# A change to a kernel

A Trainium2 kernel in Tile for eight cores. Each change is traced through the code before it is run; then its result is given, and at the end why.

## The inputs

From the reference program:

~~~python
D_MODEL = 1024
BATCH = 1
SEQ = 512
DEPTH = 1
GRID_W = 64
CTX_LEN = 256
N_HEADS = 8
QK_NOPE_DIM = 64
QK_ROPE_DIM = 32
V_HEAD_DIM = 64
Q_LORA_RANK = 384
KV_LORA_RANK = 256
ROPE_THETA = 10000.0
CONV_DIM = 512
CONV_WIDTH = 3
D_FF = 2816
Q_BLOCK = 128
EPS = 1e-6
ATTN_DIM = N_HEADS * V_HEAD_DIM
KV_END = KV_LORA_RANK
KR_END = KV_END + QK_ROPE_DIM
Q_END = KR_END + Q_LORA_RANK
CX_END = Q_END + CONV_DIM
CB_END = CX_END + CONV_DIM
CC_END = CB_END + CONV_DIM
GA_END = CC_END + D_MODEL
GC_END = GA_END + D_MODEL
IN_COLS = GC_END
kernel_name = 'hybrid_mla_shortconv_convffn_dit_block'
_drawn_inputs = setup_float32
def setup_float32(seed: int = 0) -> dict:
    key = jax.random.key(0)
    ks = jax.random.split(key, 24)
    L, D = DEPTH, D_MODEL
    def nrm(k, shape, fan_in, gain=1.0):
        return jax.random.normal(k, shape, jnp.float32) * (gain * fan_in ** -0.5)
    def norm_gain(k, shape):
        return 1.0 + 0.05 * jax.random.normal(k, shape, jnp.float32)
    def bias(k, shape):
        return 0.02 * jax.random.normal(k, shape, jnp.float32)
    return {
        'x': jax.random.normal(ks[0], (BATCH, SEQ, D), jnp.float32),
        'c': jax.random.normal(ks[1], (BATCH, D), jnp.float32),
        'ctx': jax.random.normal(ks[2], (BATCH, CTX_LEN, D), jnp.float32),
        'c_ctx': jax.random.normal(ks[3], (D,), jnp.float32),
        'w_ada': nrm(ks[4], (L, D, 6 * D), D, 0.5),
        'b_ada': bias(ks[5], (L, 6 * D)),
        'norm1_g': norm_gain(ks[6], (L, D)),
        'w_in': nrm(ks[7], (L, D, IN_COLS), D),
        'q_norm_g': norm_gain(ks[8], (L, Q_LORA_RANK)),
        'kv_norm_g': norm_gain(ks[9], (L, KV_LORA_RANK)),
        'w_uq': nrm(ks[10], (L, Q_LORA_RANK, N_HEADS * (QK_NOPE_DIM + QK_ROPE_DIM)), Q_LORA_RANK),
        'w_ukv': nrm(ks[11], (L, KV_LORA_RANK, N_HEADS * (QK_NOPE_DIM + V_HEAD_DIM)), KV_LORA_RANK),
        'conv_w': nrm(ks[12], (L, CONV_WIDTH, CONV_DIM), CONV_WIDTH),
        'conv_b': bias(ks[13], (L, CONV_DIM)),
        'w_attn_out': nrm(ks[14], (L, ATTN_DIM, D), ATTN_DIM),
        'w_conv_out': nrm(ks[15], (L, CONV_DIM, D), CONV_DIM),
        'w_o': nrm(ks[16], (L, D, D), D),
        'norm2_g': norm_gain(ks[17], (L, D)),
        'w_up': nrm(ks[18], (L, D, 2 * D_FF), D),
        'ffn_conv_w': nrm(ks[19], (L, CONV_WIDTH, 2 * D_FF), CONV_WIDTH),
        'ffn_conv_b': bias(ks[20], (L, 2 * D_FF)),
        'w_down': nrm(ks[21], (L, D_FF, D), D_FF),
        'final_g': norm_gain(ks[22], (D,)),
    }
def setup_float32(seed=0):
    import zlib
    import numpy as np
    out = dict(_drawn_inputs(seed))
    spreads = {}
    factors = {'ctx': 8.0,
     'c_ctx': 4.159,
     'norm1_g': 3.045,
     'q_norm_g': 8.0,
     'kv_norm_g': 8.0,
     'w_uq': 4.16,
     'conv_b': 26.147,
     'norm2_g': 3.579,
     'ffn_conv_b': 8.0}
    for name, (base, spread) in spreads.items():
        noise = np.random.default_rng([zlib.crc32(name.encode()), seed]).standard_normal(out[name].shape)
        drawn = base * np.exp(spread * noise) if base else spread * noise
        out[name] = __import__('jax').numpy.asarray(drawn.astype(out[name].dtype))
    for name, factor in factors.items():
        out[name] = (out[name] * factor).astype(out[name].dtype)
    return out
def setup_inputs():
    return {k: jnp.asarray(v).astype(jnp.bfloat16) for k, v in setup_float32(0).items()}
~~~

## The kernel

This version passes the check below. Lines that stand in the diff are not repeated here, as marked.

~~~python
import contextlib
import numpy as np
import ml_dtypes
from concourse import bass, mybir
AF = mybir.ActivationFunctionType
ALU = mybir.AluOpType
AX = mybir.AxisListType
BF = mybir.dt.bfloat16
F32 = mybir.dt.float32
R8 = ("core_a", "core_b", "hbm")
GROUPS = [list(range(8))]
EPS = 1e-6
def input_shard_spec():
    return {
        "w_ada": (None, R8, None),
        "c": (None, R8),
        "c_ctx": (R8,),
        "ctx": (None, R8, None),
        "conv_w": (None, None, R8),
        "conv_b": (None, R8),
        "w_down": (None, R8, None),
    }
def rope_tables():
    t = np.arange(512)
    inv = 10000.0 ** (-np.arange(0, 16, 2, dtype=np.float64) / 16)
    ang = np.stack([(t // 64)[:, None] * inv, (t % 64)[:, None] * inv], axis=1)
    cos = np.repeat(np.cos(ang)[:, :, None, :], 2, axis=2).reshape(512, 32)
    sin = np.sin(ang)
    sgn = np.stack([-sin, sin], axis=2).reshape(512, 32)
    tab = np.zeros((8, 128, 160))
    for r in range(8):
        own = slice(64 * r, 64 * r + 64)
        tab[r, 0:64, 0:64] = 1.0
        tab[r, 64:96, 0:64] = cos[own].T
        tab[r, 96:128, 0:64] = sgn[own].T
        tab[r, :, 0:64] *= 96 ** -0.5
        tab[r, 0:32, 64:128] = cos[own].T
        tab[r, 32:64, 64:128] = sgn[own].T
        tab[r, 0:32, 128:160] = 1.0
    dup = np.zeros((64, 128))
    for i in range(64):
        dup[i, 64 + i % 32] = 1.0
        dup[i, 96 + i % 32] = 1.0
    return tab.reshape(1024, 160), dup
def kernel(tc, ins, outs):
    nc = tc.nc
    out = outs[0]
    pid = nc.partition_id()
    tab_np, dup_np = rope_tables()
    tab_d = nc.inline_tensor(tab_np.astype(np.float32), name="ropetab")
    dup_d = nc.inline_tensor(dup_np.astype(np.float32), name="krdup")
    id_d = nc.inline_tensor(np.eye(128).astype(ml_dtypes.bfloat16), name="ident")
    V, S, T, G = nc.vector, nc.scalar, nc.tensor, nc.gpsimd
    def after(a, b):
# ... lines 55 to 69 stand in the diff
        def bank(name, dt=F32):
            return pools[0].tile([128, 512 if dt == F32 else 1024], dt, name=name, tag="bank", bufs=pools[1])
        def st(shape, name, dt=BF, **kw):
            return sb.tile(shape, dt, name=name, **kw)
        xr = st([96, 1024], "xr")
        ada = st([128, 6144], "ada", tag="ada")
        ccol = st([128, 2], "ccol")
        ident = st([128, 128], "ident_sb")
        prm = st([80, 128], "prm")
        wmk = st([128, 8, 320], "wmk")
# ... lines 80 to 87 stand in the diff
        cw2 = st([4, 64], "cw2")
        wao = st([128, 4, 1024], "wao")
        wco = st([128, 4, 1024], "wco")
        wo = st([128, 8, 1024], "wo")
        wup = st([128, 8, 704], "wup", tag="fall1")
        wdn = st([128, 3, 1024], "wdn")
        w_in = ins["w_in"][0].rearrange("(k p) f -> p k f", p=128)
        w_up = ins["w_up"][0].rearrange("(k p) f -> p k f", p=128)
        x = ins["x"][0]
        sy = nc.sync.dma_start
        G.dma_start(out=ccol[:, 0:1], in_=ins["c"][:].rearrange("o p -> p o"))
        G.dma_start(out=ccol[:, 1:2], in_=ins["c_ctx"][:].unsqueeze(1))
        sy(out=ada[:, 0:1024], in_=ins["w_ada"][0][:, 0:1024])
        sy(out=xr[0:64], in_=x[bass.ds(pid * 64, 64), :])
        sy(out=xr[64:96], in_=ins["ctx"][0])
        sy(out=ada[:, 1024:2048], in_=ins["w_ada"][0][:, 1024:2048])
        sy(out=ident[:], in_=id_d[:])
        sy(out=prm[0:48], in_=ins["b_ada"].rearrange("o (t f) -> (o t) f", f=128))
        sy(out=prm[48:56], in_=ins["norm1_g"].rearrange("o (t f) -> (o t) f", f=128))
        sy(out=prm[72:75], in_=ins["q_norm_g"].rearrange("o (t f) -> (o t) f", f=128))
        sy(out=prm[75:77], in_=ins["kv_norm_g"].rearrange("o (t f) -> (o t) f", f=128))
# ... lines 109 to 114 stand in the diff
        epst = st([128, 1], "epst", F32)
        zer = st([128, 512], "zer")
        pr = st([64, 514], "pr")
        V.memset(zer[:], 0.0)
        V.memset(ones[:], 1.0)
        V.memset(epst[:], EPS)
        V.memset(pr[:, 0:1], 0.0)
        V.memset(pr[:, 513:514], 0.0)
        wcount = [0]
        def warm(n):
            wcount[0] += 1
            b = bank(f"warm{wcount[0]}")
            for i in range(n):
                T.matmul(b[:], zer[:, 0:128], zer[:], start=True, stop=True)
        warm(9)
        ch = st([128, 2], "ch", F32)
        ce = st([128, 2], "ce", F32)
        scf = st([128, 2], "scf", F32)
        schl = st([128, 2, 2], "schl")
        V.tensor_scalar(ch[:], ccol[:], -1.0, 80.0, ALU.mult, ALU.min)
        S.activation(ce[:], ch[:], AF.Exp)
        table(0, AF.Sqrt)
        V.tensor_scalar(ce[:], ce[:], 1.0, None, ALU.add)
        V.reciprocal(ce[:], ce[:])
# ... lines 139 to 156 stand in the diff
        sy(out=loc[:], in_=tab_d[bass.ds(pid * 128, 128), :])
        sy(out=dup[:], in_=dup_d[:])
        sy(out=wuq[:], in_=ins["w_uq"][0].rearrange("(k p) f -> p k f", p=128))
        sy(out=cw2[0:3], in_=ins["conv_w"][0])
        sy(out=cw2[3:4], in_=ins["conv_b"][:])
        fw = ins["ffn_conv_w"][0]
        fb = ins["ffn_conv_b"]
        for j in range(2):
            sy(out=cw[4 * j:4 * j + 3], in_=fw[:, bass.ds(pid * 352 + 2816 * j, 352)])
            sy(out=cw[4 * j + 3:4 * j + 4], in_=fb[:, bass.ds(pid * 352 + 2816 * j, 352)])
        junk = st([96, 1024], "junk")
        rsx = st([96, 1], "rsx", F32)
        dgh = st([96, 2, 96], "dgh")
        S.activation(junk[:], xr[:], AF.Square, scale=1.0 / 32, accum_out=rsx[:])
        S.activation(rsx[:], rsx[:], AF.Sqrt, bias=epst[0:96])
        V.reciprocal(rsx[:], rsx[:])
        V.tensor_scalar(dgh[:, 0], ident[0:96, 0:96], rsx[:], None, ALU.mult)
        V.scalar_tensor_tensor(dgh[:, 1], ident[0:96, 0:96], rsx[:], dgh[:, 0], ALU.mult, ALU.subtract)
        warm(2)
        xo = bank("xo", BF)
        xoT = st([128, 8, 64], "xoT")
        for k in range(8):
            T.transpose(xo[:, k * 64:(k + 1) * 64], xr[0:64, k * 128:(k + 1) * 128], ident[0:64, 0:64])
        ptx = big("ptx")
        for k in range(8):
            c0 = 512 * (k // 4) + 96 * (k % 4)
            for j in range(2):
                T.matmul(ptx[:, c0:c0 + 96], xr[:, k * 128:(k + 1) * 128], dgh[:, j], start=(j == 0), stop=(j == 1))
        px = [ptx[:, 512 * j:512 * j + 384].rearrange("p (k t) -> p k t", t=96) for j in range(2)]
        xcT = st([128, 8, 32], "xcT", F32)
        for j in range(2):
            S.copy(xcT[:, 4 * j:4 * j + 4], px[j][:, :, 64:96])
        pc = st([128, 80], "pc", F32)
        pt = bank("pt_prm", BF)
# ... lines 191 to 198 stand in the diff
                        pc[:, 0:16].unsqueeze(2).broadcast_to([128, 16, 2]), ALU.add)
        a1 = st([128, 8, 2], "a1", F32)
        V.scalar_tensor_tensor(a1[:], modu[:, 1], 1.0, pc[:, 48:56].unsqueeze(2).broadcast_to([128, 8, 2]), ALU.add, ALU.mult)
        hl = st([128, 8, 96], "hl")
        xnT = st([128, 8, 64], "xnT", F32)
        hct = st([128, 8, 32], "hct", F32)
        for j in range(2):
            sl = slice(4 * j, 4 * j + 4)
            V.tensor_tensor(xnT[:, sl], px[j][:, :, 0:64], a1[:, sl, 0:1].broadcast_to([128, 4, 64]), ALU.mult)
# ... lines 208 to 222 stand in the diff
        for lp, w, c0, m, o0, n in regions:
            for k in range(8):
                T.matmul(lp[0:m, o0:o0 + n], w[:, k, c0:c0 + m], hl[:, k, 0:n], start=(k == 0), stop=(k == 7))
        sqk = st([128, 192], "sqk")
        sqq = st([128, 192], "sqq")
# ... lines 228 to 243 stand in the diff
            T.matmul(sp[:, 0:96], ones[:], sqk[:, 96 * k:96 * k + 96], start=(k == 0), stop=(k == 1))
        for k in range(2):
            T.matmul(sp[0:96, 96:97], sqk[:, 96 * k:96 * k + 96], ones[:, 0:1], start=(k == 0), stop=(k == 1))
        krp = bank("krp")
        T.matmul(krp[:, 0:96], dup[:], krt[:], start=True, stop=True)
        for k in range(3):
            T.matmul(sp2[:, 0:64], ones[:], sqq[:, 64 * k:64 * k + 64], start=(k == 0), stop=(k == 2))
        rsb = st([128, 160], "rsb", F32)
        rst = st([96, 1], "rst", F32)
        krs = st([128, 96], "krs")
        S.activation(rsb[:, 0:96], sp[:, 0:96], AF.Sqrt, bias=epst[:])
        S.activation(rst[:], sp[0:96, 96:97], AF.Sqrt, bias=epst[0:96])
        S.copy(krs[64:128, :], krp[64:128, 0:96])
# ... lines 257 to 269 stand in the diff
        kp = big("kp")
        for h in range(8):
            c0 = 512 * (h // 4) + 96 * (h % 4)
            i = 0
            for cs in (chi, clo):
                for k in range(2):
                    T.matmul(kp[0:64, c0:c0 + 96], wukv[:, k, h * 128:h * 128 + 64], cs[:, 96 * k:96 * k + 96], start=(i == 0), stop=(i == 3))
                    i += 1
        kl = st([64, 8, 96], "kl")
        for j in range(2):
            V.tensor_tensor(kl[:, 4 * j:4 * j + 4, :], kp[0:64, 512 * j:512 * j + 384].rearrange("p (h t) -> p h t", t=96),
                            rsb[0:64, 0:96].unsqueeze(1).broadcast_to([64, 4, 96]), ALU.mult)
        vp = bank("vp")
        for k in range(2):
            T.matmul(vp[0:96, :].rearrange("p (h d) -> p h d", d=64), chi[:, 96 * k:96 * k + 96],
                     wukv[:, k, :].rearrange("p (h d) -> p h d", d=128)[:, :, 64:128], start=(k == 0), stop=(k == 1))
        vl = st([96, 8, 64], "vl")
        S.activation(vl[:].rearrange("p h d -> p (h d)"), vp[0:96, :], AF.Copy, scale=rst[:])
        table(1, AF.Tanh)
        qp = bank("qp")
        for h in range(8):
            i = 0
            for cs in (chi, clo):
                for k in range(3):
                    T.matmul(qp[:, h * 64:h * 64 + 64], wuq2[:, k, h, :], cs[:, 192 + 64 * k:256 + 64 * k], start=(i == 0), stop=(i == 5))
# ... lines 295 to 307 stand in the diff
        wao_d = ins["w_attn_out"][0].rearrange("(k p) f -> p k f", p=128)
        wco_d = ins["w_conv_out"][0].rearrange("(k p) f -> p k f", p=128)
        wo_d = ins["w_o"][0].rearrange("(k p) f -> p k f", p=128)
        def loads(w, d, n):
            for j in range(0, w.shape[1], n):
                chain.append(sy(out=w[:, j:j + n], in_=d[:, j:j + n]))
        loads(wco, wco_d, 1)
        for j in range(2, 6):
            chain.append(sy(out=ada[:, 1024 * j:1024 * j + 1024], in_=ins["w_ada"][0][:, 1024 * j:1024 * j + 1024]))
        loads(wo, wo_d, 1)
        loads(wao, wao_d, 1)
        after(chain[0], dl)
        for i in range(3, len(chain)):
            after(chain[i], chain[i - 3])
        h2 = hall[:].rearrange("p k r t -> p k (r t)")
        sbg = st([64, 512], "sbg")
# ... lines 324 to 331 stand in the diff
                T.matmul(p[0:m, :], w[:, k], h2[:, k, :], start=(k == 0), stop=(k == 7))
            return p
        widths = (128, 128, 96, 128, 128, 96)
        cols = (0, 128, 256, 352, 480, 608)
        pw = bank("pw", BF)
        T.transpose(pw[0:64, 32:36], cw2[:], ident[0:4, 0:4])
        for j in range(3):
# ... lines 339 to 355 stand in the diff
        rsm = st([128, 4], "rsm", F32)
        oT = st([64, 8, 64], "oT")
# ... lines 358 to 365 stand in the diff
            V.reduce_max(nmx[:, t:t + 1], s[:, 0:768], AX.X, negate=True)
            Ps[t] = st([128, 768], "P", tag="P", bufs=3)
            S.activation(Ps[t][:], s[:, 0:768], AF.Exp, bias=nmx[:, t:t + 1], accum_out=sm[:, t:t + 1])
        def xproj(half):
            if half == 0:
                gps["x"] = bank("xp")
            for k in range(4 * half, 4 * half + 4):
                T.matmul(gps["x"][:], wc[:, k, 0:2, :].rearrange("p j f -> p (j f)"), h2[:, k, :], start=(k == 0), stop=(k == 7))
# ... lines 374 to 386 stand in the diff
                gps[j] = bank(f"gp{j}")
            for k in range(4 * half, 4 * half + 4):
                T.matmul(gps[j][:], wg[:, k, j, :], h2[:, k, :], start=(k == 0), stop=(k == 7))
            if half:
                S.activation(gt[:, j, :], gps[j][:], AF.Tanh, scale=0.5)
        def diag(t):
            V.reciprocal(rsm[:, t:t + 1], sm[:, t:t + 1])
# ... lines 394 to 419 stand in the diff
        take(0)
        zmul()
# ... lines 422 to 455 stand in the diff
            chain.append(sy(out=wup[:, :, 352 * j:352 * j + 352], in_=w_up[:, :, bass.ds(pid * 352 + 2816 * j, 352)]))
        chain.append(sy(out=wdn[:, 0:2, :], in_=ins["w_down"][0][0:256].rearrange("(k p) f -> p k f", p=128)))
        chain.append(sy(out=wdn[0:96, 2, :], in_=ins["w_down"][0][256:352]))
        after(chain[0], lo)
# ... lines 460 to 472 stand in the diff
            for k in range(4):
                T.matmul(yc[:, m * 64:m * 64 + 64], wco[:, k, m * 128:(m + 1) * 128], zall[:, 2 * k, :], start=(k == 0), stop=(k == 3))
        t2 = st([128, 8, 64], "t2")
        V.scalar_tensor_tensor(t2[:], g16[:, 8:16], 1.0, yc[:].rearrange("p (m t) -> p m t", t=64), ALU.add, ALU.mult)
        S.copy(paired(oall)[64:128, :, 0], paired(oall)[0:64, :, 1])
        ya = [bank("ya0"), bank("ya1")]
        t1 = st([128, 8, 64], "t1")
        for j in range(2):
            for m in range(4 * j, 4 * j + 4):
                for k in range(4):
                    T.matmul(ya[j][:, (m % 4) * 64:(m % 4) * 64 + 64], wao[:, k, m * 128:(m + 1) * 128], oall[:, 2 * k, :], start=(k == 0), stop=(k == 3))
            sl = slice(4 * j, 4 * j + 4)
# ... lines 485 to 491 stand in the diff
        wp = [bank("wp0"), bank("wp1")]
        for j in range(2):
            for m in range(4 * j, 4 * j + 4):
                for k in range(8):
                    T.matmul(wp[j][:, (m % 4) * 64:(m % 4) * 64 + 64], wo[:, k, m * 128:(m + 1) * 128], t1[:, k, :], start=(k == 0), stop=(k == 7))
            sl = slice(4 * j, 4 * j + 4)
# ... lines 498 to 504 stand in the diff
        warm(12)
        rs2 = st([128, 64], "rs2", F32)
        S.activation(rs2[:], ssp[:, 0:64], AF.Sqrt, bias=epst[:])
# ... lines 508 to 519 stand in the diff
        ups = {}
        def up_part(i, j, kh):
            w, c0 = widths[i], cols[i + 3 * j]
            if kh == 0:
                ups[i, j] = bank(f"up{i}_{j}")
            for k in range(4):
                T.matmul(ups[i, j][0:w, :], wup[:, 4 * kh + k, c0:c0 + w],
                         hfa[kh][:, k].rearrange("p r t -> p (r t)"), start=(kh == 0 and k == 0), stop=(kh == 1 and k == 3))
        upad = st([96, 514], "upad")
# ... lines 529 to 557 stand in the diff
            for k in ks:
                w = widths[k]
                T.matmul(dps[c][:], wdn[0:w, k, c * 128:(c + 1) * 128], act[0:w, k, :], start=(k == 0), stop=(k == 2))
        up_part(0, 1, 0)
# ... lines 562 to 588 stand in the diff
                S.activation(part[:, c, :], dps[c][:], AF.Copy, scale=modl[:, 24 + c:25 + c])
# ... lines 590 to 597 stand in the diff
        nsp = bank("nsp")
        fps = [bank("fp0"), bank("fp1")]
        for hh in range(2):
            for q in (2 * hh, 2 * hh + 1):
                o0 = 128 * (q % 2)
                for r in range(8):
                    T.matmul(fps[hh][:, o0:o0 + 128], ident[:], rv[q][:, r].rearrange("p c t -> p (c t)"), start=(r == 0), stop=(r == 7))
            xs = x2[:, hh * 4:hh * 4 + 4, :]
            V.tensor_tensor(xs.rearrange("p c t -> p (c t)"), fps[hh][:, 0:256], x1T[:, hh * 4:hh * 4 + 4, :].rearrange("p c t -> p (c t)"), ALU.add)
            S.activation(sq2[:, hh * 4:hh * 4 + 4, :], xs, AF.Square, scale=1.0 / 32)
            V.tensor_tensor(x2b[:, hh * 4:hh * 4 + 4, :], xs, pc[:, 64 + hh * 4:68 + hh * 4].unsqueeze(2).broadcast_to([128, 4, 64]), ALU.mult)
        for c in range(8):
            T.matmul(nsp[0:64, 0:1], sq2[:, c, :], ones[:, 0:1], start=(c == 0), stop=(c == 7))
# ... lines 611 to 623 stand in the diff
~~~

## The check

Each version is built for the chip and then run in the instruction-level simulator with its race detector on. The run must end, and the outputs must be finite and agree with the reference within bounds. A version can fail by a data race, a semaphore race, a deadlock, NaN or inf, wrong values, a read of memory that it has not written, or a refusal by the build. The simulator fills memory that was never written with NaN and refuses most reads of bytes that still belong to an earlier tile. Tile gives a tile its slot at its first write; tiles of one tag take their slots in the order in which the code first writes them, while other ready work may be reordered; a deadlock over slots is found when the kernel is built. The race detector takes semaphore waits and drains, with what follows from them, as order. Queue order serves between TensorE's matmuls and transposes, except in the row-tile case below; on another engine it does not order a compute instruction's write after an earlier compute instruction's read, whatever the distance. It also counts as data races, when nothing orders them, two engines on one PSUM bank and 32-partition quadrant, reads included; two matmuls from different row tiles of one tiling mode into one bank and quadrant; and two Pool instructions in which different Q7 cores both read or both write the same 16 partitions, the cores being counted from each operand's start partition. A wait on an engine's compute instruction covers its earlier compute instructions. Most reads of SBUF or PSUM bytes last written under another tensor's name are refused, padding included.

## Change 1, to the kernel above

~~~diff
--- before.py
+++ after.py
@@ -55,15 +55,18 @@
         tc.add_manual_dep(a.ins, b.ins.name,
                           mybir.DependencyInfo(mybir.DependencyClass.Sync, mybir.DependencyReason.DATA),
                           reason="order of issue")
+    state = {"next": 0}
     def exchange(*parts):
-        dsts = [p[0] for p in parts]
-        with tc.collective(replica_groups=GROUPS, shared_outs=dsts, sems=len(parts)) as cc:
-            incs = [cc.remote_dma_broadcast_einops(d, s, remote_sem=cc.sems[i], **{form: pat})
-                    for i, (d, s, form, pat) in enumerate(parts)]
-            for i, d in enumerate(dsts):
-                cc.wait_inc(cc.sems[i], incs[i], acquire=[d])
+        cc, first = state["cc"], state["next"]
+        state["next"] += len(parts)
+        incs = [cc.remote_dma_broadcast_einops(d, s, remote_sem=cc.sems[first + i], **{form: pat})
+                for i, (d, s, form, pat) in enumerate(parts)]
+        def arrive(which=range(len(parts))):
+            for i in which:
+                cc.wait_inc(cc.sems[first + i], incs[i], acquire=[parts[i][0]])
+        return arrive
     with tc.manual_schedule(engines={mybir.EngineType.SP, mybir.EngineType.PE, mybir.EngineType.DVE, mybir.EngineType.Activation, mybir.EngineType.Pool}), tc.sbuf_pool(name="sb", bufs=1) as sb, \
-            contextlib.ExitStack() as stack:
+            contextlib.ExitStack() as stack, contextlib.ExitStack() as links:
         pools = [stack.enter_context(tc.tile_pool(name="ps", bufs=1, space=bass.MemoryType.PSUM)), 4]
         def big(name, rows=128):
             return pools[0].tile([rows, 1024], F32, name=name, tag="big", bufs=2)
@@ -80,8 +83,8 @@
         wmq = st([128, 8, 384], "wmq")
         loc = st([128, 160], "loc", F32)
         dup = st([64, 128], "dup", F32)
-        wuq = st([128, 3, 768], "wuq", tag="rcv0")
-        wukv = st([128, 2, 1024], "wukv", tag="rcv1")
+        wuq = st([128, 3, 768], "wuq")
+        wukv = st([128, 2, 1024], "wukv")
         wc = st([128, 8, 3, 64], "wc")
         wg = st([128, 8, 2, 128], "wg")
         cw = st([8, 352], "cw")
@@ -109,6 +112,20 @@
         sy(out=prm[56:64], in_=ins["norm2_g"].rearrange("o (t f) -> (o t) f", f=128))
         sy(out=prm[64:72], in_=ins["final_g"].rearrange("(t f) -> t f", f=128))
         dmy = st([1, 8], "dmy", F32)
+        allp_a = st([128, 8, 32], "allp_a", F32)
+        allp_b = st([128, 8, 32], "allp_b", F32)
+        hall = st([128, 8, 8, 64], "hall", tag="fall0")
+        KT = st([128, 8, 96], "KT")
+        qT = st([128, 8, 64], "qT")
+        vv = st([96, 8, 64], "vv")
+        zall = st([128, 8, 64], "zall")
+        gall = st([128, 8, 2, 64], "gall")
+        oall = st([128, 8, 64], "oall")
+        hfa = [st([128, 4, 8, 64], f"hfa{j}") for j in range(2)]
+        rv = [st([128, 8, 2, 64], f"rcv{q}") for q in range(4)]
+        state["cc"] = links.enter_context(tc.collective(
+            replica_groups=GROUPS, sems=16,
+            shared_outs=[t[:] for t in (allp_a, allp_b, hall, KT, qT, vv, zall, gall, oall, *hfa, *rv)]))
         def table(i, func):
             S.activation(dmy[:, i:i + 1], epst[0:1], func)
         ones = st([128, 128], "ones")
@@ -139,18 +156,17 @@
         V.tensor_tensor(scf[:], ce[:], ccol[:], ALU.mult)
         V.tensor_copy(schl[:, 0], scf[:])
         V.tensor_tensor(schl[:, 1], scf[:], schl[:, 0], ALU.subtract)
-        def mod_part(name, t0, n, nv):
+        def mod_part(name, t0, n, nv, allp):
             mp = bank("mp_" + name)
             for t in range(n):
                 for j in range(nv):
                     T.matmul(mp[:, nv * t:nv * t + nv], ada[:, (t0 + t) * 128:(t0 + t + 1) * 128], schl[:, j, 0:nv], start=(j == 0), stop=(j == nv - 1))
             part = st([128, nv * n], "part_" + name, F32)
-            allp = st([128, 8, nv * n], "allp_" + name, F32)
             red = st([128, n, nv], "red_" + name, F32)
             trig = V.tensor_copy(part[:], mp[:, 0:nv * n])
-            exchange((allp[:], part[:], "repeat", "R p f -> S p R f"))
-            return lambda: V.tensor_reduce(red[:].rearrange("p t v -> p (t v)"), allp[:].rearrange("p r f -> p f r"), AX.X, ALU.add), red, trig
-        reduce_a, red, mod_a = mod_part("a", 0, 16, 2)
+            arrive = exchange((allp[:], part[:], "repeat", "R p f -> S p R f"))
+            return arrive, lambda: V.tensor_reduce(red[:].rearrange("p t v -> p (t v)"), allp[:].rearrange("p r f -> p f r"), AX.X, ALU.add), red, trig
+        arrive_a, reduce_a, red, mod_a = mod_part("a", 0, 16, 2, allp_a)
         after(sy(out=wmk[:, :, 0:288], in_=w_in[:, :, 0:288]), mod_a)
         sy(out=wmq[:], in_=w_in[:, :, 288:672])
         sy(out=wukv[:], in_=ins["w_ukv"][0].rearrange("(k p) f -> p k f", p=128))
@@ -191,8 +207,9 @@
         T.transpose(pt[:, 0:77], prm[0:77, :], ident[0:77, 0:77])
         V.tensor_copy(pc[:, 0:77], pt[:, 0:77])
         for h in range(2):
-            G.tensor_copy(wmk[:, :, 288:320].rearrange("p k (a h j) -> p k a h j", a=2, h=2)[:, :, :, h],
-                          wmk[:, :, 256:288].rearrange("p k (a h j) -> p k a h j", a=2, h=2)[:, :, :, 1 - h])
+            S.copy(wmk[:, :, 288:320].rearrange("p k (a h j) -> p k a h j", a=2, h=2)[:, :, :, h],
+                   wmk[:, :, 256:288].rearrange("p k (a h j) -> p k a h j", a=2, h=2)[:, :, :, 1 - h])
+        arrive_a()
         reduce_a()
         modu = st([128, 2, 8, 2], "modu", F32)
         V.tensor_tensor(modu[:].rearrange("p c t v -> p (c t) v"), red[:],
@@ -208,15 +225,14 @@
             G.tensor_tensor(hct[:, sl], xcT[:, sl], a1[:, sl, 1:2].broadcast_to([128, 4, 32]), ALU.mult)
             mh = V.tensor_tensor(hl[:, sl, 0:64], xnT[:, sl], modu[:, 0, sl, 0:1].broadcast_to([128, 4, 64]), ALU.add)
             G.tensor_tensor(hl[:, sl, 64:96], hct[:, sl], modu[:, 0, sl, 1:2].broadcast_to([128, 4, 32]), ALU.add)
-        hall = st([128, 8, 8, 64], "hall", tag="fall0")
-        exchange((hall[:], hl[:, :, 0:64], "repeat", "R p k t -> S p k R t"))
+        hall_in = exchange((hall[:], hl[:, :, 0:64], "repeat", "R p k t -> S p k R t"))
         V.tensor_copy(xoT[:].rearrange("p k t -> p (k t)"), xo[:, 0:512])
         for j in range(3):
             l = sy(out=wc[:, :, j, :], in_=w_in[:, :, bass.ds(pid * 64 + 672 + 512 * j, 64)])
             if j == 0:
                 after(l, mh)
         sy(out=wg[:], in_=w_in[:, :, bass.ds(pid * 256 + 2208, 256)].rearrange("p k (c f) -> p k c f", c=2))
-        warm(3)
+        warm(7)
         lk, lq = bank("lk"), bank("lq")
         regions = [(lk, wmk, 0, 128, 0, 96), (lk, wmk, 128, 128, 96, 96), (lk, wmk, 256, 64, 192, 96),
                    (lq, wmq, 0, 128, 0, 64), (lq, wmq, 128, 128, 64, 64), (lq, wmq, 256, 128, 128, 64)]
@@ -228,16 +244,18 @@
         krt = st([64, 96], "krt", F32)
         chi = st([128, 384], "chi")
         clo = st([128, 384], "clo")
-        def hilo(lp, i0, n, g, o0):
+        groups = [(lk, 0, 96, 75, 0), (lk, 96, 96, 76, 96), (lq, 0, 64, 72, 192), (lq, 64, 64, 73, 256), (lq, 128, 64, 74, 320)]
+        def lows(which):
+            for lp, i0, n, g, o0 in which:
+                V.scalar_tensor_tensor(clo[:, o0:o0 + n], lp[:, i0:i0 + n], pc[:, g:g + 1], chi[:, o0:o0 + n], ALU.mult, ALU.subtract)
+        S.activation(sqk[:], lk[:, 0:192], AF.Square, scale=1.0 / 16)
+        for lp, i0, n, g, o0 in groups[:2]:
             V.tensor_scalar(chi[:, o0:o0 + n], lp[:, i0:i0 + n], pc[:, g:g + 1], None, ALU.mult)
-            V.scalar_tensor_tensor(clo[:, o0:o0 + n], lp[:, i0:i0 + n], pc[:, g:g + 1], chi[:, o0:o0 + n], ALU.mult, ALU.subtract)
-        S.activation(sqk[:], lk[:, 0:192], AF.Square, scale=1.0 / 16)
+        lows(groups[:2])
         V.tensor_tensor(krt[:], lk[0:64, 192:288], loc[0:64, 64:160], ALU.mult)
-        hilo(lk, 0, 96, 75, 0)
-        hilo(lk, 96, 96, 76, 96)
         S.activation(sqq[:], lq[:, 0:192], AF.Square, scale=384 ** -0.5)
-        for k in range(3):
-            hilo(lq, 64 * k, 64, 72 + k, 192 + 64 * k)
+        for lp, i0, n, g, o0 in groups[2:]:
+            S.activation(chi[:, o0:o0 + n], lp[:, i0:i0 + n], AF.Copy, scale=pc[:, g:g + 1])
         sp = bank("sp")
         sp2 = bank("sp2")
         for k in range(2):
@@ -257,13 +275,14 @@
         S.activation(rsb[:, 96:160], sp2[:, 0:64], AF.Sqrt, bias=epst[:])
         V.reciprocal(rst[:], rst[:])
         V.reciprocal(rsb[:, 0:96], rsb[:, 0:96])
+        lows(groups[2:])
         tq = st([128, 64], "tq", F32)
         V.reciprocal(rsb[:, 96:160], rsb[:, 96:160])
         V.tensor_tensor(tq[:], loc[:, 0:64], rsb[:, 96:160], ALU.mult)
         wuq2 = st([128, 3, 8, 128], "wuq2")
         wq4 = wuq[:].rearrange("p k (n d) -> p k n d", d=96)
         for k in range(3):
-            (V.tensor_copy if k == 1 else S.copy)(wuq2[:, k, :, 0:96], wq4[:, k])
+            (G.tensor_copy if k == 2 else V.tensor_copy)(wuq2[:, k, :, 0:96], wq4[:, k])
             for h in range(2):
                 G.tensor_copy(wuq2[:, k, :, 96:128].rearrange("p n (a h j) -> p n a h j", a=2, h=2)[:, :, :, h],
                               wq4[:, k, :, 64:96].rearrange("p n (a h j) -> p n a h j", a=2, h=2)[:, :, :, 1 - h])
@@ -295,13 +314,15 @@
                     i += 1
         ql = st([128, 8, 64], "ql")
         mq = V.tensor_tensor(ql[:], qp[:].rearrange("p (h t) -> p h t", t=64), tq[:].unsqueeze(1).broadcast_to([128, 8, 64]), ALU.mult)
-        KT = st([128, 8, 96], "KT")
-        qT = st([128, 8, 64], "qT")
-        vv = st([96, 8, 64], "vv")
-        exchange((KT[0:64], kl[:], "rearrange", "R p S t -> S p R t"),
-                 (KT[64:128], krs[64:128, :], "repeat", "R p t -> S p R t"),
-                 (vv[:], vl[:], "rearrange", "R p S t -> S p R t"),
-                 (qT[:], ql[:], "rearrange", "R p S t -> S p R t"))
+        kv_in = exchange((KT[0:64], kl[:], "rearrange", "R p S t -> S p R t"),
+                         (KT[64:128], krs[64:128, :], "repeat", "R p t -> S p R t"),
+                         (vv[:], vl[:], "rearrange", "R p S t -> S p R t"),
+                         (qT[:], ql[:], "rearrange", "R p S t -> S p R t"))
+        hall_in()
+        kv_in()
+        V2 = st([128, 6, 64], "V2")
+        for a in range(4):
+            G.tensor_copy(V2[32 * a:32 * a + 32, 4:6, :], vv[64:96].rearrange("p (r a) d -> p r a d", a=4)[:, :, a])
         dly = st([128, 512], "dly", F32)
         dl = S.copy(dly[:], ql[:].rearrange("p h t -> p (h t)"))
         chain = []
@@ -324,8 +345,6 @@
         sx = st([64, 512], "sx")
         gt = st([128, 2, 512], "gt")
         zT = st([64, 8, 64], "zT")
-        zall = st([128, 8, 64], "zall")
-        gall = st([128, 8, 2, 64], "gall")
         def proj(name, w, m):
             p = bank(name)
             for k in range(8):
@@ -339,17 +358,16 @@
             T.transpose(pw[0:widths[j], j * 8:j * 8 + 8], cw[:, cols[j]:cols[j] + widths[j]], ident[0:8, 0:8])
         w2c = st([64, 4], "w2c", F32)
         V.tensor_copy(w2c[:], pw[0:64, 32:36])
-        d2 = st([64, 3, 64], "d2")
         fc = st([128, 3, 8], "fc", F32)
         for k in range(3):
-            V.tensor_scalar(d2[:, k, :], ident[0:64, 0:64], w2c[:, k:k + 1], None, ALU.mult)
             V.tensor_copy(fc[0:widths[k], k, :], pw[0:widths[k], k * 8:k * 8 + 8])
         cp = proj("cp", wc[:, :, 2, :], 64)
         S.copy(sx[:], cp[0:64, :])
+        for two in range(2):
+            S.copy(V2[64 * two:64 * two + 64, 0:4, :], vv[0:64].rearrange("p (r two) d -> p r two d", two=2)[:, :, two])
         dtap = st([96, 3, 128], "dtap")
         for k in range(3):
             G.tensor_scalar(dtap[:, k, :], ident[0:96, :], fc[0:96, 2, k:k + 1], None, ALU.mult)
-        K2 = KT[:].rearrange("p r t -> p (r t)")
         Q2 = qT[:].rearrange("p r t -> p (r t)")
         nmx = st([128, 4], "nmx", F32)
         sm = st([128, 4], "sm", F32)
@@ -358,8 +376,9 @@
         Ps, ss, PTs = {}, {}, {}
         def scores(t):
             s = big(f"s{t}")
-            for n0, n1 in ((0, 512), (512, 768)):
-                T.matmul(s[:, n0:n1], Q2[:, t * 128:(t + 1) * 128], K2[:, n0:n1], start=True, stop=True)
+            for n0, k0, n in ((0, 0, 64), (512, 64, 32)):
+                T.matmul(s[:, n0:n0 + 8 * n].rearrange("p (r t) -> p r t", t=n), Q2[:, t * 128:(t + 1) * 128],
+                         KT[:, :, k0:k0 + n], start=True, stop=True)
             ss[t] = s
         def soft(t):
             s = ss[t]
@@ -374,13 +393,15 @@
         def zmul():
             V.tensor_tensor(pr[:, 1:513], gps["x"][0:64, :], sx[:], ALU.mult)
             S.copy(sbg[:], gps["x"][64:128, :])
-        def zconv():
-            gps["z"] = bank("zp")
-            for k in range(3):
-                T.matmul(gps["z"][0:64, :], d2[:, k, :], pr[:, k:k + 512], start=(k == 0), stop=(k == 2))
-        def zout():
-            V.scalar_tensor_tensor(zT[:].rearrange("p s t -> p (s t)"), gps["z"][0:64, :], w2c[:, 3:4], sbg[:], ALU.add, ALU.mult)
-            exchange((zall[0:64], zT[:], "rearrange", "R p S t -> S p R t"))
+        cz = st([64, 512], "cz", F32)
+        def zstep(i):
+            if i == 0:
+                S.activation(cz[:], pr[:, 0:512], AF.Identity, scale=w2c[:, 0:1], bias=w2c[:, 3:4])
+            elif i < 3:
+                V.scalar_tensor_tensor(cz[:], pr[:, i:i + 512], w2c[:, i:i + 1], cz[:], ALU.mult, ALU.add)
+            else:
+                V.tensor_tensor(zT[:].rearrange("p s t -> p (s t)"), cz[:], sbg[:], ALU.mult)
+                return exchange((zall[0:64], zT[:], "rearrange", "R p S t -> S p R t"))
         gps = {}
         def gate(j, half):
             if half == 0:
@@ -394,26 +415,26 @@
             dgs[t] = st([128, 128], "dg", tag="dg", bufs=2)
             V.tensor_scalar(dgs[t][:], ident[:], rsm[:, t:t + 1], None, ALU.mult)
         def flip(t):
-            PTs[t] = st([96, 8, 128], "PT", tag="PT", bufs=2)
+            PTs[t] = st([128, 6, 128], "PT", tag="PT", bufs=2)
             for j in range(2):
                 pjs[t, j] = bank(f"p{j}_{t}")
-                for k in range(4):
-                    T.matmul(pjs[t, j][0:96, k * 128:(k + 1) * 128], Ps[t][:, (4 * j + k) * 96:(4 * j + k + 1) * 96], dgs[t][:], start=True, stop=True)
+                for k in range(4 - 2 * j):
+                    T.matmul(pjs[t, j][:, k * 128:(k + 1) * 128], Ps[t][:, (4 * j + k) * 128:(4 * j + k + 1) * 128], dgs[t][:], start=True, stop=True)
         def take(t):
-            for j in range(2):
-                (S.copy if j else V.tensor_copy)(PTs[t][:, 4 * j:4 * j + 4].rearrange("p k q -> p (k q)"), pjs[t, j][0:96, :])
+            V.tensor_copy(PTs[t][:, 0:4].rearrange("p k q -> p (k q)"), pjs[t, 0][:])
+            S.copy(PTs[t][:, 4:6].rearrange("p k q -> p (k q)"), pjs[t, 1][:, 0:256])
         def values(t):
             ops[t] = bank(f"op{t}")
-            for k in range(8):
-                T.matmul(ops[t][0:64, 0:128], vv[:, k, :], PTs[t][:, k, :], start=(k == 0), stop=(k == 7))
+            for k in range(6):
+                T.matmul(ops[t][0:64, 0:128], V2[:, k, :], PTs[t][:, k, :], start=(k == 0), stop=(k == 5))
         def put(t):
             return V.tensor_copy(oT[:, 2 * t:2 * t + 2].rearrange("p s t -> p (s t)"), ops[t][0:64, 0:128])
         dgs, pjs, ops = {}, {}, {}
+        xproj(0)
         scores(0)
         scores(1)
         soft(0)
         soft(1)
-        xproj(0)
         xproj(1)
         diag(0)
         flip(0)
@@ -422,34 +443,39 @@
         scores(2)
         diag(1)
         gate(0, 0)
+        flip(1)
         values(0)
-        flip(1)
         soft(2)
+        zstep(0)
         take(1)
         put(0)
         scores(3)
-        zconv()
+        zstep(1)
         diag(2)
         gate(0, 1)
+        flip(2)
         values(1)
-        flip(2)
         soft(3)
         take(2)
+        zstep(2)
         put(1)
-        zout()
+        diag(3)
         gate(1, 0)
-        diag(3)
+        flip(3)
         values(2)
-        flip(3)
+        z_in = zstep(3)
         take(3)
+        gate(1, 1)
         put(2)
-        reduce_b, red2, _ = mod_part("b", 16, 32, 1)
-        gate(1, 1)
+        g_in = exchange((gall[:], gt[:], "rearrange", "R p c (S t) -> S p R c t"))
         values(3)
         lo = put(3)
-        oall = st([128, 8, 64], "oall")
-        exchange((oall[0:64], oT[:], "rearrange", "R p S t -> S p R t"),
-                 (gall[:], gt[:], "rearrange", "R p c (S t) -> S p R c t"))
+        z_in()
+        o_in = exchange((oall[0:64], oT[:], "rearrange", "R p S t -> S p R t"))
+        arrive_b, reduce_b, red2, _ = mod_part("b", 16, 32, 1, allp_b)
+        g_in()
+        o_in()
+        arrive_b()
         table(2, AF.Sqrt)
         chain = []
         for j in range(2):
@@ -460,13 +486,9 @@
         def paired(a):
             return a[:].rearrange("p (r two) t -> p r two t", two=2)
         V.tensor_copy(paired(zall)[64:128, :, 0], paired(zall)[0:64, :, 1])
-        reduce_b()
         modl = st([128, 32], "modl", F32)
-        V.tensor_tensor(modl[:], red2[:, :, 0], pc[:, 16:48], ALU.add)
         g1h = st([128, 8], "g1h", F32)
-        V.tensor_scalar(g1h[:], modl[:, 0:8], 0.5, None, ALU.mult)
         a2 = st([128, 8], "a2", F32)
-        V.scalar_tensor_tensor(a2[:], modl[:, 16:24], 1.0, pc[:, 56:64], ALU.add, ALU.mult)
         g16 = gall[:].rearrange("p r c t -> p (r c) t")
         yc = bank("yc")
         for m in range(8):
@@ -485,7 +507,11 @@
             V.scalar_tensor_tensor(t1[:, 4 * j:4 * j + 4], g16[:, 4 * j:4 * j + 4], 1.0,
                                    ya[j][:, 0:256].rearrange("p (m t) -> p m t", t=64), ALU.add, ALU.mult)
             V.tensor_tensor(t1[:, sl], t1[:, sl], t2[:, sl], ALU.add)
-        warm(3)
+        reduce_b()
+        V.tensor_tensor(modl[:], red2[:, :, 0], pc[:, 16:48], ALU.add)
+        V.tensor_scalar(g1h[:], modl[:, 0:8], 0.5, None, ALU.mult)
+        V.scalar_tensor_tensor(a2[:], modl[:, 16:24], 1.0, pc[:, 56:64], ALU.add, ALU.mult)
+        warm(2)
         x1T = st([128, 8, 64], "x1T", F32)
         sq1 = st([128, 8, 64], "sq1")
         xa = st([128, 8, 64], "xa", F32)
@@ -498,7 +524,7 @@
             V.tensor_tensor(x1T[:, sl], wp[j][:, 0:256].rearrange("p (m t) -> p m t", t=64), g1h[:, sl].unsqueeze(2).broadcast_to([128, 4, 64]), ALU.mult)
             V.tensor_tensor(x1T[:, sl], x1T[:, sl], xoT[:, sl], ALU.add)
             S.activation(sq1[:, sl], x1T[:, sl], AF.Square, scale=1.0 / 32)
-            V.tensor_tensor(xa[:, sl], x1T[:, sl], a2[:, sl].unsqueeze(2).broadcast_to([128, 4, 64]), ALU.mult)
+            G.tensor_tensor(xa[:, sl], x1T[:, sl], a2[:, sl].unsqueeze(2).broadcast_to([128, 4, 64]), ALU.mult)
         ssp = bank("ssp")
         for k in range(8):
             T.matmul(ssp[:, 0:64], ones[:], sq1[:, k, :], start=(k == 0), stop=(k == 7))
@@ -508,12 +534,12 @@
         table(4, AF.Silu)
         V.reciprocal(rs2[:], rs2[:])
         hf = st([128, 8, 64], "hf")
-        hfa = [st([128, 4, 8, 64], f"hfa{j}") for j in range(2)]
         for j in range(2):
             sl = slice(4 * j, 4 * j + 4)
             V.tensor_tensor(xa[:, sl], xa[:, sl], rs2[:].unsqueeze(1).broadcast_to([128, 4, 64]), ALU.mult)
             V.tensor_tensor(hf[:, sl], xa[:, sl], modl[:, 8 + 4 * j:12 + 4 * j].unsqueeze(2).broadcast_to([128, 4, 64]), ALU.add)
-        exchange(*[(hfa[j][:], hf[:, 4 * j:4 * j + 4], "repeat", "R p k t -> S p k R t") for j in range(2)])
+        hf_in = exchange(*[(hfa[j][:], hf[:, 4 * j:4 * j + 4], "repeat", "R p k t -> S p k R t") for j in range(2)])
+        hf_in()
         stack.close()
         pools[:] = [stack.enter_context(tc.tile_pool(name="ps2", bufs=1, space=bass.MemoryType.PSUM)), 8]
         act = st([128, 3, 512], "act")
@@ -529,29 +555,36 @@
         V.memset(upad[:, 0:1], 0.0)
         V.memset(upad[:, 513:514], 0.0)
         cvs = {}
-        def conv(i, j):
+        cv = {}
+        def tap(i, j):
             w, f0 = widths[i], 4 * j
-            u = ups[i, j]
-            cv = st([128, 512], "cv", F32, tag="cv", bufs=2)
+            cv[i, j] = st([128, 512], "cv", F32, tag=f"cv{j}", bufs=2)
             cvs[i, j] = st([128, 512], "cvb", tag=f"cvb{j}", bufs=2)
-            S.activation(cv[0:w, :], u[0:w, :], AF.Identity, scale=fc[0:w, i, f0 + 1:f0 + 2], bias=fc[0:w, i, f0 + 3:f0 + 4])
-            V.scalar_tensor_tensor(cv[0:w, 1:512], u[0:w, 0:511], fc[0:w, i, f0:f0 + 1], cv[0:w, 1:512], ALU.mult, ALU.add)
-            V.tensor_copy(cvs[i, j][0:w, 511:512], cv[0:w, 511:512])
-            V.scalar_tensor_tensor(cvs[i, j][0:w, 0:511], u[0:w, 1:512], fc[0:w, i, f0 + 2:f0 + 3], cv[0:w, 0:511], ALU.mult, ALU.add)
-        def finish(i):
+            S.activation(cv[i, j][0:w, :], ups[i, j][0:w, :], AF.Identity, scale=fc[0:w, i, f0 + 1:f0 + 2], bias=fc[0:w, i, f0 + 3:f0 + 4])
+        def left(i, j):
+            w, f0 = widths[i], 4 * j
+            c = cv[i, j]
+            V.scalar_tensor_tensor(c[0:w, 1:512], ups[i, j][0:w, 0:511], fc[0:w, i, f0:f0 + 1], c[0:w, 1:512], ALU.mult, ALU.add)
+            G.tensor_copy(cvs[i, j][0:w, 511:512], c[0:w, 511:512])
+        def right(i, j):
+            w, f0 = widths[i], 4 * j
+            V.scalar_tensor_tensor(cvs[i, j][0:w, 0:511], ups[i, j][0:w, 1:512], fc[0:w, i, f0 + 2:f0 + 3], cv[i, j][0:w, 0:511], ALU.mult, ALU.add)
+        gsx = {}
+        def silu(i):
             w = widths[i]
-            gs = st([128, 512], "gs", tag="gs", bufs=2)
+            gsx[i] = st([128, 512], "gs", tag="gs", bufs=2)
             if i < 2:
-                S.activation(gs[0:w, :], cvs[i, 0][0:w, :], AF.Silu)
+                S.activation(gsx[i][0:w, :], cvs[i, 0][0:w, :], AF.Silu)
             else:
                 gc = bank("gc")
                 for k in range(3):
                     T.matmul(gc[0:w, :], dtap[0:w, k, 0:w], upad[0:w, k:k + 512], start=(k == 0), stop=(k == 2))
-                S.activation(gs[0:w, :], gc[0:w, :], AF.Silu, bias=fc[0:w, i, 3:4])
-            V.tensor_tensor(act[0:w, i, :], cvs[i, 1][0:w, :], gs[0:w, :], ALU.mult)
+                S.activation(gsx[i][0:w, :], gc[0:w, :], AF.Silu, bias=fc[0:w, i, 3:4])
+        def gated(i):
+            w = widths[i]
+            V.tensor_tensor(act[0:w, i, :], cvs[i, 1][0:w, :], gsx[i][0:w, :], ALU.mult)
         dps = {}
         part = st([128, 8, 512], "dpart", tag="ada")
-        rv = [st([128, 8, 2, 64], f"rcv{q}") for q in range(4)]
         def down(c, ks):
             if c not in dps:
                 dps[c] = bank(f"dp{c}")
@@ -562,27 +595,42 @@
         up_part(0, 0, 0)
         up_part(1, 1, 0)
         up_part(0, 1, 1)
-        conv(0, 1)
+        tap(0, 1)
         up_part(0, 0, 1)
-        conv(0, 0)
-        finish(0)
+        tap(0, 0)
+        left(0, 1)
+        left(0, 0)
+        right(0, 1)
+        right(0, 0)
+        silu(0)
         up_part(1, 1, 1)
-        conv(1, 1)
+        tap(1, 1)
+        left(1, 1)
+        gated(0)
         for kh in range(2):
             up_part(1, 0, kh)
-        conv(1, 0)
-        finish(1)
+        tap(1, 0)
+        right(1, 1)
+        left(1, 0)
         for kh in range(2):
             up_part(2, 1, kh)
-        conv(2, 1)
+        tap(2, 1)
+        right(1, 0)
+        silu(1)
+        left(2, 1)
+        gated(1)
+        right(2, 1)
         for kh in range(2):
             up_part(2, 0, kh)
         S.copy(upad[:, 1:513], ups[2, 0][0:96, :])
-        for c in range(2):
-            down(c, (0, 1))
-        finish(2)
-        for c in range(2, 7):
-            down(c, (0, 1))
+        for c in range(4):
+            down(c, (0,))
+        silu(2)
+        gated(2)
+        for c in range(4, 7):
+            down(c, (0,))
+        for c in range(7):
+            down(c, (1,))
         for c in range(8):
             down(c, (2,) if c < 7 else (0, 1, 2))
             if c % 2:
@@ -590,8 +638,9 @@
             else:
                 V.tensor_scalar(part[:, c, :], dps[c][:], modl[:, 24 + c:25 + c], None, ALU.mult)
         table(5, AF.Sqrt)
-        exchange(*[(rv[q][:], part[:, 2 * q:2 * q + 2], "rearrange", "R p c (S t) -> S p R c t") for q in range(4)])
+        rv_in = exchange(*[(rv[q][:], part[:, 2 * q:2 * q + 2], "rearrange", "R p c (S t) -> S p R c t") for q in range(4)])
         warm(5)
+        rv_in()
         x2 = st([128, 8, 64], "x2", F32)
         x2b = st([128, 8, 64], "x2b")
         sq2 = st([128, 8, 64], "sq2")
@@ -611,13 +660,18 @@
         rs3 = st([64, 1], "rs3", F32)
         S.activation(rs3[:], nsp[0:64, 0:1], AF.Sqrt, bias=epst[0:64])
         V.reciprocal(rs3[:], rs3[:])
-        ot = bank("ot", BF)
+        ot = [bank("ot0", BF), bank("ot1", BF)]
         for c in range(8):
-            T.transpose(ot[0:64, c * 128:(c + 1) * 128], x2b[:, c, :], ident[:])
+            T.transpose(ot[c // 4][0:64, (c % 4) * 128:(c % 4 + 1) * 128], x2b[:, c, :], ident[:])
         fin = st([64, 1024], "fin")
-        V.tensor_scalar(fin[:, 0:512], ot[0:64, 0:512], rs3[:], None, ALU.mult)
-        S.activation(fin[:, 512:1024], ot[0:64, 512:1024], AF.Copy, scale=rs3[:])
+        V.tensor_scalar(fin[:, 0:512], ot[0][0:64, 0:512], rs3[:], None, ALU.mult)
+        S.activation(fin[:, 512:1024], ot[1][0:64, 0:512], AF.Copy, scale=rs3[:])
+        links.close()
         fall = [st([64, 8, 512], f"fall{j}", tag=f"fall{j}") for j in range(2)]
-        exchange(*[(fall[j][:], fin[:, 512 * j:512 * j + 512], "repeat", "R p f -> S p R f") for j in range(2)])
+        with tc.collective(replica_groups=GROUPS, shared_outs=[f[:] for f in fall], sems=2) as cc:
+            incs = [cc.remote_dma_broadcast_einops(fall[j][:], fin[:, 512 * j:512 * j + 512], remote_sem=cc.sems[j], repeat="R p f -> S p R f")
+                    for j in range(2)]
+            for j in range(2):
+                cc.wait_inc(cc.sems[j], incs[j], acquire=[fall[j][:]])
         for j in range(2):
             sy(out=out[0].rearrange("(r p) f -> p r f", p=64)[:, :, 512 * j:512 * j + 512], in_=fall[j][:])
~~~

### Trace

1. Hunks in order.
   - `exchange` now uses one shared collective, with semaphores from `state["next"]`, and returns `arrive`.
   - `wuq`/`wukv` lose their shared tags. All receive tiles but `fall` move to the top under `sems=16`.
   - `mod_part` takes `allp`. The `wmk` shuffle moves from Pool to ScalarE.
   - The hi/lo split is regrouped. `wuq2` copies change engine. KV receives stay grouped and `V2` is added.
   - `d2`, `K2` and the conv matmuls go. `scores` columns are reordered and `cz` is added.
   - PT becomes [128,6,128]. Attention, gate and exchange order changes.
   - `reduce_b` moves later and `xa` goes to Pool. The FFN conv splits into tap/left/right/silu/gated with tags `cv0/cv1`. `down` is reordered.
   - `ot` becomes two banks. The last exchange has its own collective after `links.close()`.

2. Semaphore count. Calls in code order: a takes 0; hall 1; kv 2–5; z 6 (inside `zstep(3)`); gate 7; o 8; b 9; hf 10–11; rv 12–15. That is 16, equal to `sems=16`. Each index belongs to one transfer and one `wait_inc`, so no two increments can satisfy the wrong wait.

3. Could a send overwrite a peer's live bytes now that the per-exchange entry is gone? Each destination is received once. Only `hall` shares a tag (`fall0`) and it is the first tile there. `wuq`/`wukv` no longer lie under `rcv0/rcv1`. `fall0/1` are reused only after `links.close()`, in a fresh collective. Nothing is reused while the long collective is open.

4. Cross-core waiting. `arrive_a` follows send a; `hall_in`, `kv_in` follow both sends; `z_in` follows sends z and gate; `g_in`, `o_in`, `arrive_b` follow sends o and b; `hf_in`, `rv_in` follow theirs. Every core runs the same order, and no send depends on a wait whose own send comes later. No cycle of cores forms.

5. First reads. `hall` is read through `h2` after `hall_in()`. KT, qT and vv are read after `kv_in()`. KT rows 0:64 come from `kl`, 64:128 from `krs`, so all 128 are filled. `zall` and `oall` arrive in rows 0:64; rows 64:128 at even r are filled by the paired copies, and the matmuls use `[:, 2 * k, :]`, even only. The local writes to rows 64:128 of `zall` and `oall` now stand inside the open collective, but no send targets those rows, so no conflicting access appears. Whether the builder objects is not shown.

6. Key order. Scores columns are r*64+t for 0..511, then 512+r*32+t. Flip block k=0 covers columns 0..127: r=0, then r=1, t 0..63. `V2[64*two..., 0:4]` takes r=2k+two, which agrees. Block 4 covers 512..639: r=0..3, partition 32a+t. `V2[32a:32a+32, 4:6]` takes r=4k'+a; block 5 starts at r=4. Six blocks of 128 make 768. Matmul outputs are 8*64=512 and 8*32=256 fp32, one bank each.

7. Pool neighbours. The four `V2` copies all read `vv[64:96]`, start 64, so the same cores read the same partitions; they write distinct partitions 32a. The ScalarE copies write columns 0:4, disjoint. The `wuq2` Pool copies all start at 0. `G.tensor_tensor(xa...)` and `G.tensor_copy(cvs...511:512)` have SBUF operands only, as Pool requires. The copy reads `c` after `left`, and `right` does not write `c`.

8. Short conv. `zstep(0)` gives w0*pr[t]+b, steps 1 and 2 add taps on pr[t+1], pr[t+2], step 3 multiplies by `sbg`. The former value was (conv+b)*sbg, so it is equal. `pr` columns 0 and 513 are zeroed. `cz` crosses from ScalarE to VectorE as a tracked tile dependence.

9. PSUM, first pool: 4 `bank` slots and two `big`.
   - `lows(groups[2:])` now holds `lq` past the reciprocals. Does `sp2` starve? lq, sp, krp, sp2 make four once `lk` is freed, and lk's readers all precede. The reciprocals need only ScalarE work on sp and sp2, so `lq` frees before `vp` and `qp` need more.
   - Attention: xp, p0_0, p1_0, then gp0. Flip(1) reuses two slots after `take(0)`/`zmul`. At `values(0)` live are gp0, p0_1, p1_1, op0: four. At `values(2)`: gp1, p0_3, p1_3, op2: four, with op1 released by `put(1)` above.
   - PT, dg and P: `take(2)` needs `values(0)`, `diag(2)` needs `flip(0)`, `soft(3)` needs `flip(0)`; all are earlier.

10. Second pool, 8 banks: six `ups`, dp0, dp1 fill it. dp2 needs `ups[0,1]`, last read in `right(0,1)`; dp3 `ups[0,0]`; gc `ups[1,1]`; dp4 `ups[1,0]`; dp5 `ups[2,1]`; dp6 the upad copy. All readers come earlier. dp7 takes gc's or an evacuated slot. Groups k=0,1,2 of one dp stay in one bank alone, start only at k=0. The skill's PSUM page says the clear touches only the written bank, so other open groups keep their bits.

11. FFN slots: cv1 gets tiles (0,1),(1,1),(2,1); the third reuses the first after `right(0,1)`. cvb1's third follows `gated(0)`. `silu(0)` reads both parts of `cvs[0,0]`, columns 0:511 from `right` and 511 from Pool. `gated(i)` precedes each `down` on k=i.

12. Two-engine bank access: `lq` is read by ScalarE for `chi`, then by VectorE `lows`; the reciprocal of `rst` ahead of `lows` waits for a ScalarE `Sqrt` that comes after those reads, so they are ordered. `ot` split into two banks separates VectorE from ScalarE at the end. `pj1` is still read by ScalarE only, `pj0` by VectorE only.

13. Space. Growth: about 4 KiB from freed tags, 4 KiB from the extra `cv` tag, 2 KiB `cz`, 768 B `V2`; PT shrinks 1 KiB. The visible large tiles (wo 16384, ada 12288, wup 11264, wao and wco 8192 each, hall, hfa, rv 8192 each) leave the total near 190 KiB, below the 208 KiB usable.

14. `reduce_b` and `modl` move past `t1`, yet `g1h` and `a2` are first read at x1T and xa, later. ScalarE `Copy` with a pointer scale on PSUM fits the engine's form. `links.close()` after `stack.close()` only mixes context order.

15. Forecast: no fault is found. The riskiest access is the local fill of `zall`/`oall` rows 64:128 inside the open collective; the sends `zall[0:64]` and `oall[0:64]` leave those rows alone. What remains is unseen builder behaviour, so a pass is expected.

Verdict before the run: it passes the check (chance of passing: 75 in 100).

### Result

The version passed the check.

## Why change 1 passed

A near version deadlocked:

~~~text
concourse.bass_interp.DeadlockException: Deadlock detected!
Tile wukv_119 (needed by I-231, InstDMACopy from kernel.py::172) is waiting for a slot of tag 'rcv1' of pool 'sb' (bufs=1); all of that tag's slots are held by rcv1_155.
If the tiles on a line above must be live at the same time, raise bufs= for their tag or give some of them another tag.
Core 0, ins I-232, InstDMACopy from kernel.py::173 deadlocked waiting for instruction I-231, InstDMACopy from kernel.py::172 to start in instruction I-232
Core 0, ins I-233, InstDMACopy from kernel.py::174 deadlocked waiting for instruction I-232, InstDMACopy from kernel.py::173 to start in instruction I-233
[cut]
~~~

From that version to this one:

~~~diff
--- before.py
+++ after.py
@@ -84,6 +84,6 @@
         loc = st([128, 160], "loc", F32)
         dup = st([64, 128], "dup", F32)
-        wuq = st([128, 3, 768], "wuq", tag="rcv0")
-        wukv = st([128, 2, 1024], "wukv", tag="rcv1")
+        wuq = st([128, 3, 768], "wuq")
+        wukv = st([128, 2, 1024], "wukv")
         wc = st([128, 8, 3, 64], "wc")
         wg = st([128, 8, 2, 128], "wg")
~~~

The easiest place to break was the slot tags of the receive tiles. The change creates `rv = [st([128, 8, 2, 64], f"rcv{q}") for q in range(4)]` near the top and names every one in `shared_outs` of the collective entered there. With the default tag taken from the tile's name, `rcv0` and `rcv1` would be the very tags that `wuq` and `wukv` carried, each with one slot (`sbuf_pool(name="sb", bufs=1)`).

The near version's run shows the result: `wukv_119` waits for a slot of tag 'rcv1', held by `rcv1_155`. Likely, entering the collective claims its shared outputs, and `rcv1` is released only after the reads of `rv` near the kernel's end. The load of `wukv` comes later in the code, after `mod_part("a", ...)`, and the work leading to those reads needs `wukv`. The queue behind that load stops too, as the message's chain of DMA instructions shows.

The lines that keep it right are `wuq = st([128, 3, 768], "wuq")` and `wukv = st([128, 2, 1024], "wukv")`: each weight then has a tag of its own. The rule on slots comes from the message: tiles live together need other tags or more `bufs`. `fall0`, still shared with `hall`, is safe because the second `fall0` is named only in the last collective, which stands in the code after the last reads of `hall`.

On a chip. No chip run of this version is shown, and a pass in the simulator leaves that open.

The trace in hindsight. The forecast was right. Step 3 decided it with "`wuq`/`wukv` no longer lie under `rcv0/rcv1`", but as an overwrite question; the slot deadlock was not named.

Step 3's "Nothing is reused while the long collective is open" holds for the destinations only: `dpart` takes the slot of tag `ada` in that time. Step 13 is right in "4 KiB from freed tags": `wuq` takes 4608 bytes and `wukv` 4096 per partition, while `rcv0` and `rcv1` shrink to 2048 each, so 4096 net. Its "8192 each" is a total for `hfa` (two of 4096) and for `rv` (four of 2048). Its "near 190 KiB" is too low: the tiles sum to about 203 KiB per partition, which is still below 208 KiB.

The pass settles the doubt in step 5 about local writes to `zall` and `oall`.

To carry over. When receive tiles move to the top into one long collective, compare their default tags, taken from names, with the tags of every tile first written later, and separate any that must be live together.
